# A change to a kernel

A Trainium2 kernel in raw Bass. Each change is traced through the code before it is run; then its result is given, and at the end why.

## The inputs

From the reference program:

~~~python
D_MODEL = 1024
BATCH = 1
SEQ = 256
DEPTH = 2
GRID_W = 64
CTX_LEN = 256
EPS = 1e-6
MIX_WIDTH = D_MODEL
FOURIER_WIDTH = MIX_WIDTH // 4
N_FOURIER_HEADS = 4
FOURIER_HEAD_DIM = FOURIER_WIDTH // N_FOURIER_HEADS
POOL_WIDTH = MIX_WIDTH // 4
POOL_WINDOWS = (2, 4, 8, 16)
POOL_GROUP_DIM = POOL_WIDTH // len(POOL_WINDOWS)
ATTN_WIDTH = MIX_WIDTH // 2
HEAD_DIM = 128
N_Q_HEADS = ATTN_WIDTH // HEAD_DIM
N_KV_HEADS = 2
Q_PER_KV = N_Q_HEADS // N_KV_HEADS
KV_WIDTH = N_KV_HEADS * HEAD_DIM
ROPE_HALF = HEAD_DIM // 2
ROPE_THETA = 10000.0
Q_BLOCK = 128
F_OFF = 0
P_OFF = F_OFF + FOURIER_WIDTH
Q_OFF = P_OFF + POOL_WIDTH
K_OFF = Q_OFF + ATTN_WIDTH
V_OFF = K_OFF + KV_WIDTH
IN_WIDTH = V_OFF + KV_WIDTH
N_EXPERTS = 16
EC_CAPACITY_FACTOR = 2
EXPERT_FF = D_MODEL
CHUNK = 64
D_RWKV = D_MODEL // 2
RWKV_HEAD = 64
RWKV_HEADS = D_RWKV // RWKV_HEAD
LORA_W = 64
LORA_A = 64
LORA_V = 32
LORA_G = 160
RWKV_GN_EPS = 64e-5
D_MLSTM = D_MODEL // 2
MLSTM_HEADS = 4
CONV_W = 4
def setup_inputs(seed=0):
    out = dict(first_inputs(seed))
    for name, value in second_inputs(seed + 1).items():
        if name != "x":
            out[name + "_2"] = value
    return out
def setup_inputs(seed=0):
    import zlib
    import numpy as np
    out = dict(_drawn_inputs(seed))
    spreads = {}
    factors = {'norm1_g': 6.621,
     'norm2_g': 4.078,
     'q_norm_g': 8.0,
     'k_norm_g': 8.0,
     'rw_w_up_2': 3.898,
     'rw_a0_2': 3.094,
     'rw_k_k_2': 197.382,
     'rw_gn_w_2': 58.832,
     'rw_gn_b_2': 129.879,
     'vres_bias_2': 200.0,
     'ml_conv_b_2': 8.0,
     'ml_i_bias_2': 200.0,
     'ml_norm_w_2': 52.93,
     'ffn1_norm_2': 8.0,
     'rw_k_a_2': 3.926,
     'rw_r_k_2': 4.021,
     'vres_down_2': 8.0,
     'vres_up_2': 8.0,
     'ffn2_norm_2': 8.0}
    for name, (base, spread) in spreads.items():
        noise = np.random.default_rng([zlib.crc32(name.encode()), seed]).standard_normal(out[name].shape)
        drawn = base * np.exp(spread * noise) if base else spread * noise
        out[name] = __import__('jax').numpy.asarray(drawn.astype(out[name].dtype))
    for name, factor in factors.items():
        out[name] = (out[name] * factor).astype(out[name].dtype)
    return out
~~~

## The kernel

This version passes the check below. Parts that the changes do not touch are left out, as marked.

~~~python
from contextlib import ExitStack
import numpy as np
import concourse.bass as bass
from concourse import mybir
F32 = mybir.dt.float32
ALU = mybir.AluOpType
ACT = mybir.ActivationFunctionType
AX = mybir.AxisListType
P = 128
D = 1024
KC = D // P
SEQ = 256
TT = SEQ // P
DEPTH = 2
NE = 16
# ... lines 16 to 23 left out
SPARE, MIXED, ONCE, ROOMY = 6, 7, 8, 9
# ... lines 25 to 28 left out
TILE = KC * 512
D_FF = 2816
FC = D_FF // P
CH = 64
ZC = 48
# ... lines 34 to 37 left out
    def at(self, n):
        return self.base + n
# ... lines 40 to 45 left out
    def settle(self):
        if self.order.count > 0:
            self.eng.wait_ge(self.order.h, self.order.count)
# ... lines 49 to 51 left out
class Core:
    def __init__(self, nc, ctx):
        self.nc = nc
        self.signals = []
        def sig(name):
            s = Signal(nc, ctx, name)
            self.signals.append(s)
            return s
        self.landed = [sig(f"weights_landed_{k}") for k in range(SLOTS + 4)]
        self.used = sig("weights_used")
# ... lines 62 to 64 left out
        self.pe2 = sig("down_products_ready")
        self.dve = sig("vector_ready")
        self.dve2 = sig("vector_copies_ready")
# ... lines 68 to 72 left out
        self.fresh = sig("residual_chunk_ready")
        self.scaled = sig("gained_chunk_ready")
# ... lines 75 to 79 left out
        self.linear = sig("gate_scaled")
        self.first = sig("conditioning_landed")
# ... lines 82 to 103 left out
        self.weighed = sig("head_weights_ready")
        self.headed = sig("head_products")
# ... lines 106 to 111 left out
        self.hturned = sig("heads_turned")
# ... lines 113 to 121 left out
        self.shared = sig("token_shares_ready")
# ... lines 123 to 126 left out
        self.given = sig("shares_turned_and_read")
# ... lines 128 to 141 left out
        self.banked = sig("output_bank_ready")
        self.mixed = sig("fourier_pool_products")
        self.mixread = sig("fourier_pool_products_read")
        self.formed = sig("pair_products_formed")
        self.masked = sig("pair_matrices_masked")
        self.flipped = sig("chunk_inputs_turned")
# ... lines 148 to 153 stand in the diff
    def end(self):
        for s in self.signals:
            s.base = s.count
    def mark(self, ins, s):
        ins.then_inc(s.h, 1)
        s.count += 1
    def load(self, eng, loads, signal=None):
        signal = self.loaded if signal is None else signal
        for place, src in loads:
            eng.dma_start(place, src).then_inc(signal.h, 16)
            signal.count += 16
    def all_loaded(self, eng):
        eng.wait_ge(self.loaded.h, self.loaded.count)
    def place_tiles(self, allowed, opened, shut):
        free, self.home, self.turn, self.due = list(range(SLOTS)) + opened[0], [], [], {}
        loads = [0] * len(self.places)
        for used in range(len(self.tiles) + 1):
# ... lines 171 to 183 left out
    def slot(self, n):
        return self.places[self.home[n]]
    def issue(self, sp, n):
        width, s = self.tiles[n]
        first = width // 2 if n in self.split else width
        sp.dma_start(self.slot(n)[:, 0:first], s[:, 0:first]).then_inc(self.landed[self.home[n]].h, 16)
        if first < width:
            sp.dma_start(self.slot(n)[:, first:width], s[:, first:width]).then_inc(self.rest.h, 16)
            self.rest.count += 16
    def follow(self, sp, n):
        for m in self.due.get(n + 1, ()):
            self.issue(sp, m)
    def refill(self, sp, n0, count):
        for n in range(n0, n0 + count):
            if n + 1 in self.due:
                sp.wait_ge(self.used.h, n + 1)
                self.follow(sp, n)
    def arrived(self, pe, n):
        pe.wait_ge(self.landed[self.home[n]].h, 16 * self.turn[n])
def bc(ap, axis, n):
    a = ap.unsqueeze(axis)
    shape = list(a.shape)
    shape[axis] = n
    return a.broadcast_to(shape)
class Arrays:
    pass
class Norm:
    def __init__(self, K, X, H, sq, gain, source, eps=EPS):
        self.K, self.X, self.H, self.sq, self.gain, self.source, self.eps = K, X, H, sq, gain, source, eps
        self.fresh, self.given = 0, 0
        self.sum, self.var, self.r = K.tmp[:, 0:SEQ], K.tmp[:, SEQ:2 * SEQ], K.tmp[:, 2 * SEQ:3 * SEQ]
# ... lines 215 to 221 stand in the diff
    def fresh_at(self, c):
        return self.K.fresh.at(c + 1 - self.fresh)
    def scaled_at(self, c):
        return self.K.scaled.at(c + 1 - self.given)
    def gained(self, v, c):
# ... lines 227 to 246 stand in the diff
                if c + 1 < KC and c + 1 >= self.fresh:
                    self.refresh(v, c + 1)
                self.gained(v, c)
        else:
            for c in range(KC):
                self.refresh(v, c)
            v.wait_ge(self.K.fresh.h, self.K.fresh.at(KC))
            for c in range(KC):
                self.gained(v, c)
    def scalar_head(self, a_):
        K = self.K
        for c in range(KC):
            a_.wait_ge(K.fresh.h, self.fresh_at(c))
            K.mark(a_.activation(self.sq[:, c, :], self.X[:, c, :], ACT.Square), K.squared)
    def vector_sum(self, v, st, here=True):
        K, sq = self.K, self.sq
# ... lines 263 to 267 left out
    def tensor_mean(self, pe, bank):
        K = self.K
        pe.wait_ge(K.summed.h, K.summed.at(1))
        K.mark(pe.matmul(K.PS[:, bank, 0:SEQ], K.ones, self.sum, start=True, stop=True), K.mean)
    def vector_turn(self, v, st, bank):
        K = self.K
# ... lines 274 to 277 left out
        K = self.K
# ... lines 279 to 282 left out
def ada_product(K, pe, sil, n, bank):
    w = K.slot(n).rearrange("p (k f) -> p k f", k=KC)
    for k in range(KC):
        q = 32 * (k % 4)
        m = pe.matmul(K.PS[q:q + 32, bank, :], sil[:, k, :], w[:, k, :], start=k < 4, stop=k >= 4,
                      skip_group_check=True, tile_position=(0, q))
# ... lines 289 to 296 left out
def heads_project_stage(K, R, H, n, ada, bias, gain, ga, sil, cT, squares, rows, groups, loads, zero, x, sizes, gains, sq, turned, stat, first):
    nc, n0, tiles = K.nc, K.eaten, len(groups)
    n1 = n0 + 4
# ... lines 300 to 302 left out
    halves = ((0, 4), (4, 8))
# ... lines 304 to 309 left out
    with nc.Block() as block:
        @block.sync
        def _(sp):
            K.refill(sp, n0, tiles + 4)
# ... lines 314 to 318 left out
        def made(eng, c):
            t, last, count = place_of[c]
            if last:
                eng.wait_ge(K.used.h, n1 + t + 1)
# ... lines 323 to 544 left out
    nc, n0 = K.nc, K.eaten
# ... lines 546 to 554 left out
        at = h * (q.shape[2] // P) + qt
# ... lines 556 to 638 left out
        def _(sp):
            K.refill(sp, n0, NA)
# ... lines 641 to 738 left out
def share(K, v, M, S, g):
    n = S * TT
    pick = M.Pg[g % 2][:, 0:n * P].rearrange("p (t e c) -> p t e c", e=4, c=CAP)
    K.mark(v.tensor_tensor(pick, pick, bc(M.aff[:, 0:n * NE].rearrange("p (t e) -> p t e", e=NE)[:, :, 4 * g:4 * g + 4], 3, CAP), ALU.mult), K.shared)
def mix_route_stage(K, mix, R, streams, ada, norm2, bias, sil, rows, wr, wr2, M):
    nc, n0, S = K.nc, K.eaten, streams
# ... lines 745 to 750 left out
    low = K.tmp[0:2, 112:112 + NE]
    top = K.tmp[0:S * NE, 160:192].rearrange("p (j m) -> p j m", m=8)
    work, place, code = (K.tmp[0:S * NE, 256 * j:256 * j + 256] for j in (1, 2, 3))
    idle = K.tmp[:, 128:129]
    LG, PR, TURN = K.PS[:, 6, :], K.PS[:, 7, :], 384
# ... lines 756 to 762 left out
        def _(sp):
            K.refill(sp, n0, 4)
# ... lines 765 to 931 left out
def moe_stage(K, M, R, ga, shift, gate, streams, layer, loads, squares):
    n0, S = K.eaten, streams
    hs, hT = M.hs, M.hT
    TURNED, GIVEN = 2, 6
# ... lines 936 to 947 left out
        g, part = (e - 5) // 4, (e - 5) % 4
# ... lines 949 to 954 left out
        def _(sp):
            K.refill(sp, n0, 6 * NE // 2)
            if loads:
                sp.wait_ge(K.chosen.h, K.chosen.at(2))
                K.load(sp, loads)
            K.refill(sp, n0 + 6 * NE // 2, 6 * NE // 2)
# ... lines 961 to 1130 left out
    at, out = 0, {}
# ... lines 1132 to 1140 left out
def block1(K, T, second_block, layers=DEPTH):
    nc, A = K.nc, K.work
    R = K.R.rearrange("p (k t) -> p k t", k=KC)
    H = K.H.rearrange("p (k t) -> p k t", k=KC)
# ... lines 1145 to 1147 left out
    K.ga2 = ga2
    for layer in range(layers):
        last = layer == DEPTH - 1
        n_out = SEQ if last else 2 * SEQ
        streams = n_out // SEQ
        vec = K.vec[:, layer * N_VEC1:(layer + 1) * N_VEC1]
# ... lines 1154 to 1162 left out
        scr = A[:, 10240:12288]
        W = {"dft_n": A[:, 12288:13312].rearrange("p (i s t) -> p i s t", i=2, s=2),
# ... lines 1165 to 1169 left out
        loads = [(W["dft_n"], T["dft_n"]), (W["pool_m"], T["pool_m"]),
# ... lines 1171 to 1195 left out
        M = Arrays()
# ... lines 1197 to 1207 left out
VEC2, N_VEC2 = columns([("ffn1", KC), ("mix", KC), ("mu", 15), ("w0", 4), ("a0", 4), ("k_k", 4), ("k_a", 4), ("r_k", 4), ("gn_w", 4),
                        ("gn_b", 4), ("vres_b", 4), ("conv_w", 32), ("conv_b", 8), ("ml_norm", 4), ("ffn2", KC), ("gates_b", 1),
                        ("final", KC)])
NH = 8
NM = 4
NCH = SEQ // CH
# ... lines 1214 to 1360 stand in the diff
MIX_ORDER = [4 * t + j for t in MIX_TILES for j in range(4)][:-1]
def mixer_stage(K, N, Z, QK, loads, A, vc, causal, VF, layer):
    nc, n0, H = K.nc, K.eaten, N.H
    last = len(MIX_ORDER) - 1
    FIRST = (4, 5, 6, 7)
    MEAN = 0
# ... lines 1367 to 1370 left out
    rows = slice(32, 32 + NM)
    one, f, n, lf, F_, g, _, em = (A.rows[rows, k * SEQ:(k + 1) * SEQ] for k in range(8))
    M = A.M[rows, :]
# ... lines 1374 to 1378 left out
    def made(eng, p):
        if p % 4 == 3 or p == last:
            eng.wait_ge(K.used.h, n0 + p // 4 + 1)
        else:
            eng.wait_ge(K.pe.h, K.pe.at(3 * (p // 4) + p % 4 + 1))
    with nc.Block() as block:
        @block.sync
        def _(sp):
            K.load(sp, loads)
            K.refill(sp, n0, len(MIX_TILES))
        @block.tensor
        def _(pe):
            def scores(h):
                if h >= 1:
                    pe.wait_ge(K.weighed.h, K.weighed.at(h))
# ... lines 1394 to 1400 left out
            def head_out(h):
                pe.wait_ge(K.weighed.h, K.weighed.at(h + 1))
# ... lines 1403 to 1411 left out
            for k in range(KC):
                pe.wait_ge(K.scaled.h, N.scaled_at(k))
# ... lines 1414 to 1743 left out
    nc, n0, R = K.nc, K.eaten, N.X
    with nc.Block() as block:
        @block.sync
        def _(sp):
            K.refill(sp, n0, 2)
        @block.tensor
        def _(pe):
            for t in range(2):
                K.arrived(pe, n0 + t)
                w = K.slot(n0 + t).rearrange("p (k f) -> p k f", k=KC)
                for j in range(4):
                    for k in range(KC):
                        m = pe.matmul(K.PS[:, 4 * t + j, 0:SEQ], w[:, k, j * P:(j + 1) * P], mix[:, k, :],
                                      start=k == 0, stop=k == KC - 1)
                    K.mark(m, K.pe if j < 3 else K.used)
        @block.vector
        def _(v):
            for c in range(KC):
                if c % 4 < 3:
                    v.wait_ge(K.pe.h, K.pe.at(3 * (c // 4) + c % 4 + 1))
                else:
                    v.wait_ge(K.used.h, n0 + c // 4 + 1)
                K.mark(v.tensor_tensor(R[:, c, :], K.PS[:, c, 0:SEQ], R[:, c, :], ALU.add), K.fresh)
                N.gained(v, c)
            v.wait_ge(K.scaled.h, K.scaled.at(KC))
        @block.scalar
        def _(a_):
            N.scalar_head(a_)
            a_.wait_ge(K.squared.h, K.squared.at(KC))
# ... lines 1773 to 1779 left out
        def _(v):
            st = Steps(v, K.dve_order)
            for c in range(N.fresh, KC):
                N.refresh(v, c)
            N.vector_turn(v, st, 4)
            v.wait_ge(K.fresh.h, N.fresh_at(KC - 1))
            N.ready(v)
            for c in range(KC):
                K.mark(v.scalar_tensor_tensor(out=N.H[:, c, :], in0=N.X[:, c, :], scalar=N.gain[:, c:c + 1], in1=N.r,
                                              op0=ALU.mult, op1=ALU.mult), K.dve)
        @block.scalar
        def _(a_):
            N.scalar_head(a_)
            N.scalar_root(a_)
        @block.tensor
        def _(pe):
            for c in range(KC):
                pe.wait_ge(K.squared.h, K.squared.at(c + 1))
                m = pe.matmul(K.PS[:, 4, 0:SEQ], K.ones, N.sq[:, c, :], start=c == 0, stop=c == KC - 1)
            K.mark(m, K.mean)
        @block.sync
        def _(sp):
            for i in range(PIECES):
                sp.wait_ge(K.dve.h, K.dve.at(per * (i + 1)))
                sp.dma_start(out[:, i * per:(i + 1) * per, :], N.H[:, i * per:(i + 1) * per, :]).then_inc(K.stored.h, 16)
            sp.wait_ge(K.stored.h, 16 * PIECES)
# ... lines 1806 to 1809 left out
    last = None
# ... lines 1811 to 1816 left out
    last = None
# ... lines 1818 to 1836 left out
            def turn(pair, a):
                for i in range(TT):
                    for c in range(4):
                        m = pe.transpose(K.PS[:, 2 * pair + i, c * P:(c + 1) * P], a[:, c, i * P:(i + 1) * P], K.ident)
                K.mark(m, K.flipped)
            def product(bank, a, b, g):
                for i in range(TT):
                    for p in range(4):
                        for c in (2 * i, 2 * i + 1):
                            o, u = slice((c % 2) * CH, (c % 2) * CH + CH), unit(c, 2 * p + g)
                            m = pe.matmul(K.PS[o, bank + g, (u % NH) * CH:(u % NH + 1) * CH], a[o, u, :], b[o, u, :],
                                          start=u % NH == 0, stop=c >= 2 and p == 3, skip_group_check=True)
                return m
# ... lines 1850 to 1967 left out
def recurrence_stage(K, XQ, R, RK, RB, Vt, Ktt, Btt, U, SA, S, Y, wend, sq, gn_w, gn_b, BON, G, YA, YB, H, r, gates, late, out):
    nc, n0 = K.nc, K.eaten
# ... lines 1970 to 1978 left out
    with nc.Block() as block:
        @block.sync
        def _(sp):
            K.refill(sp, n0, 3)
# ... lines 1983 to 1995 left out
            def gate(j):
                if j == 0:
                    K.arrived(pe, GATES)
                w = K.slot(GATES).rearrange("p (k f) -> p k f", k=KC)
                for k in range(KC):
                    m = pe.matmul(K.PS[:, LATE_BANKS[j], 0:SEQ], w[:, k, j * P:(j + 1) * P], H[:, k, :], start=k == 0, stop=k == KC - 1)
                K.mark(m, K.late if j < 3 else K.used)
# ... lines 2003 to 2076 left out
        def _(v):
# ... lines 2078 to 2144 left out
            v.wait_ge(K.hturned.h, K.hturned.at(1))
# ... lines 2146 to 2155 left out
            for j in range(KC):
                if j < KC - 1:
                    v.wait_ge(K.headed.h, K.headed.at(j + 1))
                else:
                    v.wait_ge(K.used.h, BRANCH + 1)
                K.mark(v.tensor_tensor(ga[:, j, :], K.PS[:, A_BANKS[j % 4], 0:SEQ], ga[:, j, :], ALU.mult), K.weighed)
                v.wait_ge(K.weighed.h, K.weighed.at(j + 1))
# ... lines 2163 to 2166 left out
def block2(K, T, layers=DEPTH):
    nc, m = K.nc, K.main
    chunks = "p (c t) -> p c t"
    X = m[:, 4096:6144].rearrange(chunks, c=KC)
    H = m[:, 0:2048].rearrange(chunks, c=KC)
    Z = m[:, 6144:6144 + ZC * SEQ].rearrange(chunks, c=ZC)
    F0 = 6144 + ZC * SEQ
# ... lines 2174 to 2176 left out
        return a.rearrange(chunks, c=4)
# ... lines 2178 to 2182 left out
    vec = K.vec
    def vc(name):
        at, w = VEC2[name]
        return vec[:, at:at + w]
    K.strict, K.incl, K.heads64 = K.const("strict", CONST2), K.const("incl", CONST2), K.const("heads64", CONST2)
    K.ident, K.ones = K.const("ident", CONST2), K.const("ones", CONST2)
    causal = K.const("causal", CONST2).rearrange("p (i t) -> p i t", i=TT)
    H2 = m[:, 2048:4096].rearrange(chunks, c=KC)
# ... lines 2191 to 2201 stand in the diff
        a.wa, a.gu, a.gu2, a.G = aux[:, 0:512], aux[:, 512:1024], aux[:, 1024:1536], c4(aux[:, 1536:2560])
        a.vd, a.vu = aux[:, 2560:2816].rearrange("p (k f) -> p k f", k=KC), aux[:, 2816:3328]
        a.low, a.M = aux[:, 3328:3584], aux[:, 3584:3840]
        a.rows = m[:, F0 + 1032:F0 + 3080]
        a.VT = m[:, F0:F0 + 1032].rearrange("p (i h d) -> p i h d", i=TT, h=NM)
        a.hv = m[:, F0 + 1032:F0 + 2064].rearrange("p (i h d) -> p i h d", i=TT, h=NM)
        a.D = m[:, F0 + 2064:F0 + 3088].rearrange("p (b i t) -> p b i t", b=2, i=TT)
# ... lines 2209 to 2218 left out
        loads = [(K.const("keep", CONST2), T["consts2"][:, CONST2["keep"][0]:])] if layer == 0 else []
# ... lines 2220 to 2233 left out
        S = Z[:, 12, :].rearrange("p (a v) -> p a v", a=4)
        recurrence_stage(K, c4(z2), c4(z0), mat(z5), mat(f2), tok(e0), tok(e1), tok(s2), tok(z1), tok(z4), S, tok(d0), wend, z3,
                         vc("gn_w"), vc("gn_b"), c4(f1), a.G, c4(z0), Z[:, 15:19, :], H, mixed.r, Z[:, 31:47, :],
# ... lines 2237 to 2246 stand in the diff
    L = DEPTH
    w, mu = I["w_in_2"], I["shift_mu_2"]
    z = np.zeros((L, D, 1), w.dtype)
# ... lines 2250 to 2255 left out
    first = [(0, 1536), (1536, 1664), (1664, 1792), (1792, 1824)]
# ... lines 2257 to 2270 left out
        T[n] = c(I[n + "_2"])
    T["br_a"], T["br_b"] = col_tiles(I["br_a_2"], D)[:, 0], col_tiles(I["br_b_2"], D)[:, 0]
    T["mix_out"] = col_tiles(I["w_out_2"])
def build_tiles(K, T, layers1=DEPTH, layers2=DEPTH):
    for layer in range(layers1):
# ... lines 2276 to 2281 left out
        for e in range(1, NE):
            K.tiles += gu[e] + dn[e - 1]
        K.tiles += dn[NE - 1]
# ... lines 2285 to 2294 stand in the diff
        K.tiles += [(TILE, T["mix_out"][layer, t]) for t in range(2)]
        K.tiles += ffn(T["f2_in"], T["f2_out"])
WORK = 16896
# ... lines 2298 to 2300 left out
def program(nc, *args, layers1=DEPTH, layers2=DEPTH):
    T = dict(zip(INS, args[:-1]))
    out = args[-1]
    with ExitStack() as ctx:
        K = Core(nc, ctx)
# ... lines 2306 to 2308 left out
        main = sb("main", 4096 + 4096 + WORK)
        K.R = main[:, 0:4096]
        K.H = main[:, 4096:8192]
        K.work = main[:, 8192:8192 + WORK]
        K.HW = main[:, 4096:4096 + 8192]
        K.main = main[:, :]
        shared = sb("constants", N_CONST2 + 3840)
        consts, spare = shared[:, 0:N_CONST2], N_CONST2 + 3840 - TILE
        assert N_CONST1 <= spare
        K.vec = sb("vectors", max(DEPTH * N_VEC1, N_VEC2))[:, :]
        K.small = sb("small", 384)[:, :]
        K.tmp = sb("tmp", 1024)[:, :]
        K.sil = sb("conditioning", 256)[:, :]
        K.aux = shared[:, N_CONST2:N_CONST2 + 3840]
        K.places = [ring[:, TILE * s:TILE * (s + 1)] for s in range(SLOTS)] + [shared[:, spare:spare + TILE], K.work[:, MIX:MIX + TILE], K.H, K.work[:, ROOM:ROOM + TILE]]
        K.PS = ctx.enter_context(nc.psum_tensor("banks", [P, 8, 512], F32))[:, :, :]
# ... lines 2325 to 2327 left out
        K.ident, K.ones, K.rotT, K.pick, K.dft_d = (const(n) for n in ("ident", "ones", "rotT", "pick", "dft_d"))
        K.cos, K.sin, K.iota = const("cos"), const("sin"), const("iota")
        K.const = const
        build_tiles(K, T, layers1, layers2)
        block = layers1 * TILES1
        def allowed(n):
            more = [SPARE] if n < block else []
# ... lines 2335 to 2338 left out
        K.out = out
        with nc.Block() as block:
            @block.sync
            def _(sp):
                K.load(sp, [(K.tmp[:, 0:16], T["cT"]), (consts[:, 0:N_CONST1], T["consts1"]),
                            (K.vec[:, 0:DEPTH * N_VEC1].rearrange("p (l c) -> p l c", l=DEPTH), T["vec1"].rearrange("l p c -> p l c"))], K.first)
                R = K.R.rearrange("p (k t) -> p k t", k=KC)
                K.load(sp, [(R[:, :, 0:SEQ], T["xT"]), (R[:, :, SEQ:], T["ctxT"])], K.tokens)
                K.follow(sp, -1)
        K.end()
        keep, _ = CONST2["keep"]
# ... lines 2350 to 2389 left out
    for g, win in enumerate((2, 4, 8, 16)):
# ... lines 2391 to 2395 left out
def host_layout(np, I):
# ... lines 2397 to 2399 left out
    def col_tiles(w, width=512):
        *L, k, n = w.shape
        w = w.reshape(*L, k // P, P, n // width, width)
        r = len(L)
# ... lines 2404 to 2411 stand in the diff
    T = {}
    T["xT"] = c(I["x"][0].reshape(SEQ, KC, P).transpose(2, 1, 0))
    T["ctxT"] = c(I["ctx"][0].reshape(SEQ, KC, P).transpose(2, 1, 0))
# ... lines 2415 to 2420 left out
        T[name] = col_tiles(I[name])
    pair = [I[name].reshape(DEPTH, NE, 2, 4, P, 2, 512) for name in ("w_gate", "w_up")]
# ... lines 2423 to 2441 left out
~~~

## The check

Each version is built for the chip and then run in the instruction-level simulator with its race detector on. The run must end, and the outputs must be finite and agree with the reference within bounds. A version can fail by a data race, a semaphore race, a deadlock, NaN or inf, wrong values, a read of memory that it has not written, or a refusal by the build. The simulator fills memory that was never written with NaN and refuses most reads of bytes that still belong to an earlier tile.

## Change 1, to the kernel above

~~~diff
--- before.py
+++ after.py
@@ -148,6 +148,13 @@
         self.flipread = sig("chunk_inputs_read")
         self.inverse = sig("inverse_products")
         self.inverseT = sig("inverse_transpose_products")
+        self.mingled = sig("weight_differences_ready")
+        self.smade = sig("token_sums_ready")
+        self.copied = sig("partial_products_copied")
+        self.joined = sig("products_joined")
+        self.hread = sig("turned_hidden_read")
+        self.summed_out = sig("down_sums_complete")
+        self.turned_out = sig("down_sums_turned")
         self.split = set()
         self.tiles = []
         self.eaten = 0
@@ -215,7 +222,8 @@
     def refresh(self, v, c):
         K, x = self.K, self.X[:, c, :]
         if self.source == "products":
-            p = K.PS[:, c // 2, (c % 2) * SEQ:(c % 2 + 1) * SEQ]
+            p = K.PS[:, 2 * (c // 4):2 * (c // 4) + 2, (c % 4) * P:(c % 4 + 1) * P]
+            x = x.rearrange("p (i t) -> p i t", i=TT)
             K.mark(v.scalar_tensor_tensor(out=x, in0=p, scalar=0.5, in1=x, op0=ALU.mult, op1=ALU.add), K.fresh)
         else:
             K.mark(v.tensor_copy(x, self.source[:, c, :]), K.fresh)
@@ -227,20 +235,17 @@
         K = self.K
         v.wait_ge(K.fresh.h, self.fresh_at(c))
         K.mark(v.tensor_scalar(self.H[:, c, :], self.X[:, c, :], self.gain[:, c:c + 1], None, ALU.mult), K.scaled)
-    def vector_early(self, v, gains):
+    def vector_early(self, v):
+        for c in range(4):
+            self.refresh(v, c)
+        v.wait_ge(self.K.fresh.h, self.K.fresh.count)
+        self.fresh, self.given = 4, 0
+    def vector_gained(self, v):
         K = self.K
-        v.wait_ge(K.banked.h, K.banked.at(1))
-        self.refresh(v, 0)
-        self.refresh(v, 1)
-        v.wait_ge(K.fresh.h, K.fresh.count)
-        for c in range(2 if gains else 0):
+        for c in range(2):
             K.mark(v.tensor_scalar(self.H[:, c, :], self.X[:, c, :], self.gain[:, c:c + 1], None, ALU.mult), K.scaled)
-        v.wait_ge(K.banked.h, K.banked.at(2))
-        self.refresh(v, 2)
-        v.wait_ge(K.fresh.h, K.fresh.count)
-        self.fresh, self.given = 3, 2 if gains else 0
-        if gains:
-            v.wait_ge(K.scaled.h, K.scaled.count)
+        v.wait_ge(K.scaled.h, K.scaled.count)
+        self.given = 2
     def vector_head(self, v):
         if self.source == "products":
             for c in range(self.given, KC):
@@ -1214,147 +1219,332 @@
 GN_EPS = 64e-5
 ML_EPS = 1e-5
 EXP_M_HALF = float(np.exp(-0.5))
-def ffn_stage(K, N, scr, headed, following, gains, loads=()):
+def ffn_stage(K, N, B, headed, following, gains, loads=()):
     nc, n0, STEPS, H = K.nc, K.eaten, FC // 2, N.H
-    hid = scr[:, 0:3 * 512].rearrange("p (b c t) -> p b c t", b=3, c=2)
-    sg = scr[:, 1536:2048].rearrange("p (c t) -> p c t", c=2)
-    up = scr[:, 2048:2560].rearrange("p (c t) -> p c t", c=2)
-    BODY = 3
-    LOOPS = (STEPS - 2) // BODY
-    MEAN = 6
+    n1 = n0 + STEPS
+    MEAN, TURNED, SIDE = 6, 0, 2
+    MEAN_AT = 2 if headed else 4
+    M1, M7, M6, M2, M5, M4, M3 = range(7)
+    BANK = {M1: 4, M2: 5, M6: 6, M7: 7, M4: 1, M5: 3, M3: 2}
+    LATE = STEPS - 3
+    Hn, S, hid, low, ends = B.Hn, B.S, B.hid, B.low, B.ends
+    t0, t1 = slice(0, P), slice(P, 2 * P)
+    m1s, m7s, qs, q5s = (B.mid[:, i, :] for i in range(4))
+    def blocks(n):
+        w = K.slot(n).rearrange("p (k h f) -> p k h f", k=KC, h=2)
+        return w[:, 0:4, 0, :], w[:, 0:4, 1, :], w[:, 4:KC, 0, :], w[:, 4:KC, 1, :]
+    def rows(u):
+        w = K.slot(n1 + u)[:, 0:2 * D].rearrange("p (c f) -> p c f", c=2)
+        return w[:, 0, 0:512], w[:, 0, 512:1024], w[:, 1, 0:512], w[:, 1, 512:1024]
+    def sums(u, i):
+        return B.shares[0][:, i, u, :] if u < 5 else B.shares[1][:, i, u - 5, :]
+    def main(j):
+        return K.PS[:, 1 if j % 2 else 3, 0:SEQ]
+    def other(j):
+        return K.PS[:, 1 if j % 2 else 3, SEQ:2 * SEQ]
+    def side(j):
+        return K.PS[:, SIDE, (j % 2) * SEQ:(j % 2 + 1) * SEQ]
+    def formed(j, product):
+        return K.formed.at(6 * (j - 1) + product + 1)
+    def joined(j, i):
+        return K.joined.at(3 * (j - 1) + i)
+    def copied(j, i):
+        return K.copied.at(4 * (j - 1) + i)
+    def hidden(j, i):
+        return K.dve.at(2 + 2 * (j - 1) + i)
+    def weighed(n, i):
+        return K.mingled.at(4 * (n - n0 - 1) + i)
     with nc.Block() as block:
-        def first_hidden(pe, n):
-            K.arrived(pe, n)
-            w = K.slot(n).rearrange("p (k g f) -> p k g f", k=KC, g=2)
-            for k in range(KC):
-                if not headed:
-                    pe.wait_ge(K.scaled.h, N.scaled_at(k))
-                for c in range(2):
-                    for g in range(2):
-                        m = pe.matmul(K.PS[:, 4 + c, g * SEQ:(g + 1) * SEQ], w[:, k, g, c * P:(c + 1) * P], H[:, k, :],
-                                      start=g + k == 0, stop=g == 1 and k == KC - 1, skip_group_check=True)
-                    if k == KC - 1:
-                        m.then_inc(K.pe.h, 1)
-                if k == KC - 3:
-                    N.tensor_mean(pe, MEAN)
-        def hidden(pe, j, n, wait):
-            wait(n)
-            w = K.slot(n).rearrange("p (k g f) -> p k g f", k=KC, g=2)
-            for c in range(2):
-                pe.wait_ge(K.dve.h, K.dve.at(0) + 2 * (j - 1) + c + 1)
-                for g in range(2):
-                    for k in range(KC):
-                        m = pe.matmul(K.PS[:, 4 + c, g * SEQ:(g + 1) * SEQ], w[:, k, g, c * P:(c + 1) * P], H[:, k, :],
-                                      start=g + k == 0, stop=g == 1 and k == KC - 1, skip_group_check=True)
-                m.then_inc(K.pe.h, 1)
-        def add(pe, j, b, n, wait, first=False, last=False):
-            wait(n)
-            w = K.slot(n).rearrange("p (c f) -> p c f", c=4)[:, 0:2, :]
-            for c in range(2):
-                pe.wait_ge(K.dve.h, K.dve.at(0) + 2 * j + c + 1)
-                for o in range(KC):
-                    m = pe.matmul(K.PS[:, o // 2, (o % 2) * SEQ:(o % 2 + 1) * SEQ], w[:, c, o * P:(o + 1) * P], hid[:, b, c, :],
-                                  start=first and c == 0 and o % 2 == 0, stop=last and c == 1 and o % 2 == 1,
-                                  skip_group_check=True)
-                    if last and c == 1 and o in (1, 3):
-                        K.mark(m, K.banked)
-            m.then_inc(K.pe2.h, 1)
+        @block.sync
+        def _(sp):
+            K.load(sp, loads)
+            K.refill(sp, n0, 2 * STEPS)
         @block.tensor
         def _(pe):
-            def plain(n):
+            def first_hidden():
+                K.arrived(pe, n0)
+                w = K.slot(n0).rearrange("p (k h g f) -> p k h g f", k=KC, h=2, g=2)
+                for k in range(KC):
+                    if not headed:
+                        pe.wait_ge(K.scaled.h, N.scaled_at(k))
+                    for c in range(2):
+                        for g in range(2):
+                            m = pe.matmul(K.PS[:, 4 + c, g * SEQ:(g + 1) * SEQ], w[:, k, c, g, :], H[:, k, :],
+                                          start=g + k == 0, stop=g == 1 and k == KC - 1, skip_group_check=True)
+                        if k == KC - 1:
+                            K.mark(m, K.used if c == 1 else K.pe)
+                    if k == MEAN_AT:
+                        N.tensor_mean(pe, MEAN)
+            def product(out, a, t, b, begin, end):
+                for k in range(4):
+                    m = pe.matmul(out, a[:, k, t], b[:, k, :], start=begin and k == 0, stop=end and k == 3, skip_group_check=True)
+                return m
+            def turn(j):
+                pe.wait_ge(K.dve.h, hidden(j, 2))
+                if j > 1:
+                    pe.wait_ge(K.hread.h, K.hread.at(j - 1))
+                for place, i in enumerate((0, 2, 3, 1)):
+                    m = pe.transpose(K.PS[:, TURNED, place * P:(place + 1) * P], low[:, j % 2, i, :], K.ident)
+                K.mark(m, K.hturned)
+            def step(j):
+                n = n0 + j
+                b11, b12, b21, b22 = blocks(n)
+                T = B.T[:, j % 2]
                 K.arrived(pe, n)
-            first_hidden(pe, n0)
-            hidden(pe, 1, n0 + 1, plain)
-            add(pe, 0, 0, n0 + 2, plain, first=True)
-            with pe.Fori(0, LOOPS) as i:
-                def looped(n):
-                    pe.wait_ge(K.landed[K.home[n]].h, 16 * i + 16 * K.turn[n])
-                for b in range(BODY):
-                    n = n0 + 3 + 2 * b
-                    hidden(pe, BODY * i + b + 2, n, looped)
-                    add(pe, BODY * i + b + 1, (b + 1) % 3, n + 1, looped)
-            add(pe, STEPS - 1, (STEPS - 1) % 3, n0 + 2 * STEPS - 1, plain, last=True)
-            pe.wait_ge(K.pe2.h, K.pe2.at(STEPS))
-            pe.sem_inc(K.used.h, 2 * STEPS)
-        @block.sync
-        def _(sp):
-            def hidden_used(j):
-                sp.wait_ge(K.pe.h, 2 * j + K.pe.at(2))
-            def add_used(j):
-                sp.wait_ge(K.pe2.h, 1 * j + K.pe2.at(1))
-            K.load(sp, loads)
-            hidden_used(0)
-            K.follow(sp, n0)
-            hidden_used(1)
-            K.follow(sp, n0 + 1)
-            add_used(0)
-            K.follow(sp, n0 + 2)
-            win, wout = K.ffn_src
-            with sp.Fori(0, LOOPS - 1) as i:
-                for b in range(BODY):
-                    hidden_used(BODY * i + b + 2)
-                    sp.dma_start(K.slot(n0 + 3 + 2 * b), win[bass.ds(BODY * i + b + 5, 1), :, :]
-                                 .rearrange("o p f -> p (o f)")).then_inc(K.landed[K.home[n0 + 3 + 2 * b]].h, 16)
-                    add_used(BODY * i + b + 1)
-                    sp.dma_start(K.slot(n0 + 4 + 2 * b)[:, 0:2 * D], wout[bass.ds(BODY * i + b + 4, 1), :, :]
-                                 .rearrange("o p f -> p (o f)")).then_inc(K.landed[K.home[n0 + 4 + 2 * b]].h, 16)
-            n = n0 + 3 + 2 * BODY * (LOOPS - 1)
-            for j in range(2 + BODY * (LOOPS - 1), STEPS):
-                hidden_used(j)
-                K.follow(sp, n)
-                add_used(j - 1)
-                K.follow(sp, n + 1)
-                n += 2
-            add_used(STEPS - 1)
-            K.follow(sp, n)
-        def silu(a_, j):
-            for c in range(2):
-                a_.wait_ge(K.linear.h, 2 * j + K.linear.at(c + 1))
-                a_.activation(sg[:, c, :], sg[:, c, :], ACT.Silu).then_inc(K.act.h, 1)
+                if j == 1:
+                    pe.wait_ge(K.smade.h, K.smade.at(2))
+                if j > 2:
+                    pe.wait_ge(K.dve.h, hidden(j - 2, 2))
+                K.mark(product(main(j), Hn[:, 0:4], t0, b11, True, False), K.formed)
+                pe.wait_ge(K.mingled.h, weighed(n, 1))
+                if j == 1:
+                    pe.wait_ge(K.smade.h, K.smade.at(3))
+                K.mark(product(other(j), S[:, 2], t0, T[:, 0], False, False), K.formed)
+                if j > 1:
+                    turn(j - 1)
+                pe.wait_ge(K.mingled.h, weighed(n, 3))
+                if j == 1:
+                    pe.wait_ge(K.smade.h, K.smade.at(6))
+                pe.wait_ge(K.copied.h, copied(j, 1))
+                K.mark(product(main(j), S[:, 1], t0, T[:, 1], False, False), K.formed)
+                if j > 2:
+                    pe.wait_ge(K.joined.h, joined(j - 2, 1))
+                K.mark(product(side(j), Hn[:, 4:KC], t0, b21, True, True), K.formed)
+                pe.wait_ge(K.copied.h, copied(j, 3))
+                K.mark(product(main(j), S[:, 0], t0, b12, False, False), K.formed)
+                pe.wait_ge(K.mingled.h, weighed(n, 4))
+                K.mark(product(other(j), Hn[:, 4:KC], t1, T[:, 2], False, True), K.formed)
+                pe.wait_ge(K.copied.h, copied(j, 4))
+                K.mark(product(main(j), S[:, 3], t0, b22, False, True), K.used)
+            def add(u, i):
+                b11, b12, b21, b22 = rows(u)
+                T, n = B.TO[:, u % 3], n1 + u
+                if i == M1:
+                    K.arrived(pe, n)
+                    if u == 5:
+                        pe.wait_ge(K.shared.h, K.shared.at(8))
+                    a, b = hid[:, 2 * u, t0], b11
+                elif i == M2:
+                    a, b = hid[:, 2 * u + 1, t0], b21
+                elif i == M6:
+                    pe.wait_ge(K.mingled.h, weighed(n, 4))
+                    if u == 0:
+                        pe.wait_ge(K.shared.h, K.shared.at(4))
+                    a, b = sums(u, 1), T[:, 1, :]
+                elif i == M7:
+                    a, b = sums(u, 2), T[:, 0, :]
+                elif i == M4:
+                    if u == 0:
+                        pe.wait_ge(K.joined.h, joined(STEPS - 1, 3))
+                    a, b = hid[:, 2 * u + 1, t1], T[:, 2, :]
+                elif i == M5:
+                    if u == 0:
+                        pe.wait_ge(K.dve.h, hidden(STEPS - 1, 2))
+                    a, b = sums(u, 0), b12
+                else:
+                    a, b = sums(u, 3), b22
+                return pe.matmul(K.PS[:, BANK[i], :], a, b, start=u == 0, stop=u == STEPS - 1, skip_group_check=True)
+            def turn_out(i, bank):
+                pe.wait_ge(K.banked.h, K.banked.at(i))
+                for c in range(4):
+                    m = pe.transpose(K.PS[:, bank, c * P:(c + 1) * P], ends[:, 2 + i, c * P:(c + 1) * P], K.ident)
+                K.mark(m, K.turned_out)
+            first_hidden()
+            for j in range(1, STEPS):
+                step(j)
+            for u in range(LATE):
+                for i in (M1, M2, M6, M7, M4, M5, M3):
+                    m = add(u, i)
+                K.mark(m, K.used)
+                if u == 0:
+                    turn(STEPS - 1)
+            for i in (M1, M2, M6, M7, M4, M5, M3):
+                for u in range(LATE, STEPS):
+                    m = add(u, i)
+                if i != M3:
+                    K.mark(m, K.summed_out)
+                if i == M7:
+                    pe.wait_ge(K.hread.h, K.hread.at(STEPS - 1))
+                    turn_out(1, 0)
+                if i == M5:
+                    turn_out(2, 1)
+            m.then_inc(K.used.h, 3)
+            K.used.count += 3
+            turn_out(3, 3)
+            turn_out(4, 2)
         @block.scalar
         def _(a_):
+            def copy(j, out, src, product):
+                a_.wait_ge(K.formed.h, formed(j, product))
+                K.mark(a_.activation(out, src, ACT.Copy), K.copied)
+            def read_turned(j):
+                a_.wait_ge(K.hturned.h, K.hturned.at(j))
+                K.mark(a_.activation(hid[:, 2 * j:2 * j + 2, :], K.PS[:, TURNED, :].rearrange("p (c t) -> p c t", c=2), ACT.Copy), K.hread)
             if not headed:
                 N.scalar_head(a_)
             N.scalar_root(a_)
-            silu(a_, 0)
-            silu(a_, 1)
-            with a_.Fori(0, LOOPS) as i:
-                for b in range(BODY):
-                    silu(a_, BODY * i + b + 2)
+            for j in range(1, STEPS):
+                if j > 1:
+                    a_.wait_ge(K.joined.h, joined(j - 1, 2))
+                copy(j, m1s, main(j), M1)
+                copy(j, m7s, other(j), M7)
+                if j > 1:
+                    a_.wait_ge(K.joined.h, joined(j - 1, 3))
+                copy(j, qs, main(j), M6)
+                if j > 1:
+                    read_turned(j - 1)
+                copy(j, q5s, main(j), M5)
+                if j == 1:
+                    for c in range(2):
+                        a_.wait_ge(K.linear.h, K.linear.at(2 * c + 1))
+                        K.mark(a_.activation(B.sg0[:, c, :], B.sg0[:, c, :], ACT.Silu), K.act)
+                a_.wait_ge(K.joined.h, joined(j, 3))
+                if j > 1:
+                    a_.wait_ge(K.dve.h, hidden(j - 1, 1))
+                K.mark(a_.activation(B.sg[:, 0:3, :], B.cs[:, :, t0], ACT.Silu), K.act)
+                a_.wait_ge(K.used.h, n0 + j + 1)
+                if j > 1:
+                    a_.wait_ge(K.dve.h, hidden(j - 1, 2))
+                K.mark(a_.activation(B.sg[:, 3, :], main(j)[:, t0], ACT.Silu), K.act)
+            read_turned(STEPS - 1)
+            a_.wait_ge(K.summed_out.h, K.summed_out.at(1))
+            K.mark(a_.activation(ends[:, 0, :], K.PS[:, BANK[M1], :], ACT.Copy), K.copied)
             if loads:
                 K.all_loaded(a_)
-        def gate(v, j, b):
-            for c in range(2):
-                v.wait_ge(K.pe.h, 2 * j + K.pe.at(c + 1))
-                v.tensor_tensor(sg[:, c, :], K.PS[:, 4 + c, 0:SEQ], N.r, ALU.mult).then_inc(K.linear.h, 1)
-                v.tensor_tensor(up[:, c, :], K.PS[:, 4 + c, SEQ:2 * SEQ], N.r, ALU.mult).then_inc(K.dve2.h, 1)
-                v.wait_ge(K.dve2.h, 2 * j + K.dve2.at(c + 1))
-                v.wait_ge(K.act.h, 2 * j + K.act.at(c + 1))
-                v.tensor_tensor(hid[:, b, c, :], up[:, c, :], sg[:, c, :], ALU.mult).then_inc(K.dve.h, 1)
+            a_.wait_ge(K.copied.h, K.copied.at(4 * (STEPS - 1) + 1))
         @block.vector
         def _(v):
             st = Steps(v, K.dve_order)
+            def difference(out, a, b):
+                K.mark(v.tensor_tensor(out, a, b, ALU.subtract), K.mingled)
+            def settle():
+                v.wait_ge(K.mingled.h, K.mingled.count)
+            def mingle_begin(n, parts, T):
+                b11, b12, b21, b22 = parts
+                K.arrived(v, n)
+                difference(T[:, 0], b22, b12)
+                difference(b12, b12, b11)
+            def mingle_end(n, parts, T):
+                b11, b12, b21, b22 = parts
+                settle()
+                difference(T[:, 1], b22, b12)
+                settle()
+                difference(T[:, 2], b21, T[:, 1])
+            def mingle(j):
+                parts = blocks(n0 + j), B.T[:, j % 2]
+                if j > 2:
+                    v.wait_ge(K.used.h, n0 + j - 1)
+                mingle_begin(n0 + j, *parts)
+                mingle_end(n0 + j, *parts)
+            def mingle_out(u):
+                parts = rows(u), B.TO[:, u % 3]
+                if u > 2:
+                    v.wait_ge(K.used.h, n1 + u - 2)
+                mingle_begin(n1 + u, *parts)
+                mingle_end(n1 + u, *parts)
+            def share(part, a, b):
+                pair = hid[:, 2 * a:2 * b, :].rearrange("p (u c) t -> p u c t", c=2)
+                a11, a12, a21, a22 = pair[:, :, 0, t0], pair[:, :, 1, t0], pair[:, :, 0, t1], pair[:, :, 1, t1]
+                out = B.shares[part]
+                K.mark(v.tensor_tensor(out[:, 0], a21, a22, ALU.add), K.shared)
+                K.mark(v.tensor_tensor(out[:, 2], a11, a21, ALU.subtract), K.shared)
+                v.wait_ge(K.shared.h, K.shared.at(4 * part + 1))
+                K.mark(v.tensor_tensor(out[:, 1], out[:, 0], a11, ALU.subtract), K.shared)
+                v.wait_ge(K.shared.h, K.shared.at(4 * part + 3))
+                K.mark(v.tensor_tensor(out[:, 3], a12, out[:, 1], ALU.subtract), K.shared)
+            def join(j):
+                v.wait_ge(K.formed.h, formed(j, M2))
+                v.wait_ge(K.copied.h, copied(j, 1))
+                if j > 1:
+                    v.wait_ge(K.dve.h, hidden(j - 1, 1))
+                K.mark(v.tensor_tensor(B.cs[:, 0, :], m1s, side(j), ALU.add), K.joined)
+            def finish(j):
+                v.wait_ge(K.copied.h, copied(j, 4))
+                K.mark(v.tensor_tensor(B.cs[:, 1, :], q5s, m7s, ALU.add), K.joined)
+                v.wait_ge(K.formed.h, formed(j, M4))
+                K.mark(v.tensor_tensor(B.cs[:, 2, :], qs, other(j), ALU.add), K.joined)
+                v.wait_ge(K.act.h, K.act.at(2 + 2 * (j - 1) + 1))
+                if j > 2:
+                    v.wait_ge(K.hturned.h, K.hturned.at(j - 2))
+                v.wait_ge(K.joined.h, joined(j, 3))
+                K.mark(v.tensor_tensor(low[:, j % 2, 0:3, :], B.cs[:, :, t1], B.sg[:, 0:3, :], ALU.mult), K.dve)
+                v.wait_ge(K.act.h, K.act.at(2 + 2 * (j - 1) + 2))
+                v.wait_ge(K.used.h, n0 + j + 1)
+                K.mark(v.tensor_tensor(low[:, j % 2, 3, :], main(j)[:, t1], B.sg[:, 3, :], ALU.mult), K.dve)
+            def gate_begin():
+                for c in range(2):
+                    if c == 0:
+                        v.wait_ge(K.pe.h, K.pe.at(1))
+                    else:
+                        v.wait_ge(K.used.h, n0 + 1)
+                    K.mark(v.tensor_tensor(B.sg0[:, c, :], K.PS[:, 4 + c, 0:SEQ], N.r, ALU.mult), K.linear)
+                    K.mark(v.tensor_tensor(B.up0[:, c, :], K.PS[:, 4 + c, SEQ:2 * SEQ], N.r, ALU.mult), K.linear)
+            def gate_end():
+                for c in range(2):
+                    v.wait_ge(K.act.h, K.act.at(c + 1))
+                    v.wait_ge(K.linear.h, K.linear.at(2 * c + 2))
+                    K.mark(v.tensor_tensor(hid[:, c, :], B.up0[:, c, :], B.sg0[:, c, :], ALU.mult), K.dve)
+            def combine(out, a, b, signal):
+                K.mark(v.tensor_tensor(out, a, b, ALU.add), signal)
             if not headed:
                 N.vector_head(v)
             N.vector_sum(v, st, here=not headed)
+            first = blocks(n0 + 1), B.T[:, 1]
+            mingle_begin(n0 + 1, *first)
             N.vector_turn(v, st, MEAN)
             N.ready(v)
-            gate(v, 0, 0)
-            gate(v, 1, 1)
-            with v.Fori(0, LOOPS) as i:
-                for b in range(BODY):
-                    gate(v, BODY * i + b + 2, (b + 2) % 3)
-            if loads:
-                K.all_loaded(v)
-            following.vector_early(v, gains)
-    K.pe.count += 2 * STEPS
-    K.pe2.count += STEPS
-    K.act.count += 2 * STEPS
-    K.dve.count += 2 * STEPS
-    K.dve2.count += 2 * STEPS
-    K.linear.count += 2 * STEPS
+            for b in range(2):
+                K.mark(v.tensor_tensor(Hn[:, 4 * b:4 * b + 4, :], H[:, 4 * b:4 * b + 4, :], bc(N.r, 1, 4), ALU.mult), K.smade)
+            v.wait_ge(K.smade.h, K.smade.at(2))
+            K.mark(v.tensor_tensor(S[:, 2], Hn[:, 0:4, t0], Hn[:, 0:4, t1], ALU.subtract), K.smade)
+            K.mark(v.tensor_tensor(S[:, 0], Hn[:, 0:4, t1], Hn[:, 4:KC, t1], ALU.add), K.smade)
+            v.wait_ge(K.smade.h, K.smade.at(4))
+            K.mark(v.tensor_tensor(S[:, 1], S[:, 0], Hn[:, 0:4, t0], ALU.subtract), K.smade)
+            v.wait_ge(K.smade.h, K.smade.at(5))
+            K.mark(v.tensor_tensor(S[:, 3], Hn[:, 4:KC, t0], S[:, 1], ALU.subtract), K.smade)
+            mingle_end(n0 + 1, *first)
+            gate_begin()
+            for j in range(1, STEPS):
+                if j > 1 and j + 1 < STEPS:
+                    mingle(j + 1)
+                if j == STEPS - 1:
+                    mingle_out(0)
+                    v.wait_ge(K.used.h, n0 + STEPS - 1)
+                    share(0, 0, 5)
+                join(j)
+                if j == 1:
+                    mingle(2)
+                    gate_end()
+                finish(j)
+            mingle_out(1)
+            v.wait_ge(K.used.h, n0 + STEPS)
+            v.wait_ge(K.hread.h, K.hread.at(STEPS - 1))
+            share(1, 5, STEPS)
+            for u in range(2, STEPS):
+                mingle_out(u)
+            m1, q, u3, c11, c21, c22, c12 = (ends[:, i, :] for i in range(7))
+            v.wait_ge(K.copied.h, K.copied.at(4 * (STEPS - 1) + 1))
+            v.wait_ge(K.summed_out.h, K.summed_out.at(2))
+            combine(c11, m1, K.PS[:, BANK[M2], :], K.banked)
+            v.wait_ge(K.summed_out.h, K.summed_out.at(3))
+            st(v.tensor_tensor(q, m1, K.PS[:, BANK[M6], :], ALU.add))
+            v.wait_ge(K.summed_out.h, K.summed_out.at(4))
+            st(v.tensor_tensor(u3, q, K.PS[:, BANK[M7], :], ALU.add))
+            v.wait_ge(K.summed_out.h, K.summed_out.at(5))
+            combine(c21, u3, K.PS[:, BANK[M4], :], K.banked)
+            v.wait_ge(K.summed_out.h, K.summed_out.at(6))
+            combine(c22, u3, K.PS[:, BANK[M5], :], K.banked)
+            st(v.tensor_tensor(q, q, K.PS[:, BANK[M5], :], ALU.add))
+            v.wait_ge(K.turned_out.h, K.turned_out.at(2))
+            following.vector_early(v)
+            v.wait_ge(K.used.h, n1 + STEPS)
+            combine(c12, q, K.PS[:, BANK[M3], :], K.banked)
+            if gains:
+                if loads:
+                    K.all_loaded(v)
+                following.vector_gained(v)
+            v.wait_ge(K.turned_out.h, K.turned_out.at(4))
     K.eaten += 2 * STEPS
-    K.used.count += 2 * STEPS
     K.end()
 MIX_TILES = (3, 4, 5, 6, 7, 0, 1, 2, 9, 10, 11)
 MIX_LATE = 8
@@ -2191,11 +2381,25 @@
     sq = Z[:, 40:48, :]
     def norm(name, source, h=H):
         return Norm(K, X, h, sq, vc(name), source)
+    def buffers(Hn):
+        B, aux = Arrays(), K.aux
+        halves = "p (i u t) -> p i u t"
+        B.Hn = Hn.rearrange(chunks, c=KC)
+        B.S = aux[:, 0:2048].rearrange("p (i k t) -> p i k t", i=4, k=4)
+        B.mid, B.cs = aux[:, 2048:3072].rearrange(chunks, c=4), aux[:, 3072:3840].rearrange(chunks, c=3)
+        B.ends = aux[:, 0:3584].rearrange(chunks, c=7)
+        B.T = m[:, 6144:12288].rearrange("p (b i k f) -> p b i k f", b=2, i=3, k=4)
+        B.shares = [m[:, 9216:9216 + 2560].rearrange(halves, i=4, u=5), m[:, 6144:9216].rearrange(halves, i=4, u=6)]
+        B.TO = m[:, 12288:16896].rearrange("p (b i f) -> p b i f", b=3, i=3)
+        B.sg = m[:, 16896:17408].rearrange(chunks, c=4)
+        B.low = m[:, 17408:18432].rearrange("p (b i f) -> p b i f", b=2, i=4)
+        B.hid = m[:, F0:F0 + FC * SEQ].rearrange(chunks, c=FC)
+        B.sg0, B.up0 = B.hid[:, FC - 4:FC - 2, :], B.hid[:, FC - 2:FC, :]
+        return B
     ahead = norm("ffn1", K.R.rearrange("p (k t) -> p k t", k=KC)[:, :, 0:SEQ])
     for layer in range(layers):
-        K.ffn_src = (T["f1_in"][layer], T["f1_out"][layer])
         mixed = norm("mix", "products")
-        ffn_stage(K, ahead, m[:, F0:F0 + 2560], False, mixed, True)
+        ffn_stage(K, ahead, buffers(m[:, 2048:4096]), False, mixed, True)
         QK = m[:, 2048:4096].rearrange(chunks, c=8)
         aux = K.aux
         a = Arrays()
@@ -2237,10 +2441,9 @@
                          [4 * MIX_LATE + j - 31 for j in range(4)], H)
         second = norm("ffn2", None, H2)
         out_stage(K, H, second)
-        K.ffn_src = (T["f2_in"][layer], T["f2_out"][layer])
         more = layer + 1 < layers
         ahead = norm("ffn1" if more else "final", "products")
-        ffn_stage(K, second, m[:, F0:F0 + 2560], True, ahead, more, [(vec[:, 0:N_VEC2], T["vec2"][layer + 1])] if more else [])
+        ffn_stage(K, second, buffers(m[:, 0:2048]), True, ahead, more, [(vec[:, 0:N_VEC2], T["vec2"][layer + 1])] if more else [])
     final_stage(K, ahead, K.out)
 def host_layout2(np, I, T, fm, col_tiles, ffn_tiles, row_tiles):
     c = np.ascontiguousarray
@@ -2285,10 +2488,7 @@
         K.split.add(len(K.tiles) - 1)
     for layer in range(layers2):
         def ffn(win, wout):
-            t = [(TILE, win[layer, 0])]
-            for j in range(1, FC // 2):
-                t += [(TILE, win[layer, j]), (2 * D, wout[layer, j - 1])]
-            return t + [(2 * D, wout[layer, FC // 2 - 1])]
+            return [(TILE, win[layer, j]) for j in range(FC // 2)] + [(2 * D, wout[layer, j]) for j in range(FC // 2)]
         K.tiles += ffn(T["f1_in"], T["f1_out"])
         K.tiles += [(TILE, T["mix_in"][layer, t]) for t in MIX_TILES]
         K.tiles += [(TILE, T["br_b"][layer]), (TILE, T["mix_in"][layer, MIX_LATE]), (TILE, T["br_a"][layer])]
@@ -2404,8 +2604,8 @@
         return c(w.transpose(*range(r), r + 2, r + 1, r, r + 3)).reshape(*L, n // width, P, (k // P) * width)
     def ffn_tiles(w):
         L, k, _ = w.shape
-        w = w.reshape(L, k // P, P, 2, D_FF // 256, 256)
-        return c(w.transpose(0, 4, 2, 1, 3, 5)).reshape(L, D_FF // 256, P, TILE)
+        w = w.reshape(L, k // P, P, 2, D_FF // 256, 2, P)
+        return c(w.transpose(0, 4, 2, 1, 5, 3, 6)).reshape(L, D_FF // 256, P, TILE)
     def row_tiles(w):
         L, k, n = w.shape
         return c(w.reshape(L, k // 256, 2, P, n).transpose(0, 1, 3, 2, 4)).reshape(L, k // 256, P, 2 * n)
~~~

### Trace

1. Inventory, in diff order.
- Core gains seven signals: `mingled`, `smade`, `copied`, `joined`, `hread`, `summed_out`, `turned_out`.
- `refresh` for "products" reads a two-bank view, banks 2*(c//4) and the next, 128 columns from each.
- `vector_early` is split into refresh of chunks 0-3, and `vector_gained`, which gains chunks 0-1.
- `ffn_stage` is replaced by a seven-product scheme. Up projection: banks 1, 3 (main/other halves), 2 (side), 0 (turned), 4-5 for step 0, 6 for the mean. Down projection: banks 4,5,6,7,1,3,2, then transposes into banks 0,1,3,2.
- `buffers` lays out Hn, S, mid, cs, ends, T, shares, TO, sg, low, hid.
- Calls, the tile order and `ffn_tiles` change to match.

2. Algebra. Is the seven-product form right? `difference(T[:, 0], b22, b12)`, then b12 becomes b12-b11, T1 = b22-b12+b11, T2 = b21-T1. S0 = A21+A22, S2 = A11-A21, S1 = S0-A11, S3 = A12-S1. C11 = M1+M2; C12 = M1+M6+M5+M3; C21 = M1+M6+M7+M4 with M4 = A22*(b21-T1), the sign already folded in; C22 = M1+M6+M7+M5. In `join`, cs0 = m1s+side; in `finish`, cs1 = q5s+m7s (C22), cs2 = qs+other (C21); and main ends as C12. All match.

3. Layout. `ffn_tiles` transposes to (L, j, P, kc, c, g, p), so half h is c and its 256 columns are gate then up. `B.cs[:, :, t0]` is gate and t1 is up. `turn` places low 0,2,3,1 = C11, C21, C12, C22, giving (c0,t0),(c0,t1),(c1,t0),(c1,t1), which is what `hid[:, 2*j:2*j+2]` viewed as (c t) needs.

4. Written bits. M1 uses start=True and clears the bits of its bank; M7 into columns 256:512 uses start False and so overwrites. M6, M5 and M3 accumulate on M1, and M4 on M7. The side product starts a fresh group each step; the other half is already complete, and clearing bits keeps its data. Values hold.

5. Space. T is 2*3*4*256 = 6144 words, 6144..12288. TO is 3*3*512 = 4608, 12288..16896. sg ends at 17408 and low at 18432 = F0. hid takes 22*256 = 5632, ending at 24064 under 25088. S 2048 + mid 1024 + cs 768 = 3840, exactly aux. sg0/up0 are hid chunks 18-21, rewritten only by turned steps 9 and 10, while gate_end is in step 1. It all fits.

6. Shares over T. `share(0, 0, 5)` writes 9216..11776, inside T[:,1], after `v.wait_ge(K.used.h, n0 + STEPS - 1)` = n0+10, which covers step 9, the last odd reader. Step 10 uses T[:,0] at 6144..9216, and share(1) waits n0+11. It needs hid 0..9: joining step 9's low depended on turn(7), whose ACT copy is older, and the pair 0..4 is older still; PE issued turns through 8 by then. Hid pairs 1..4 were copied by ACT before `copied(9,4)`, which `finish(9)` waited for. Ordered.

7. Waits in the step loop. j=1: M1 needs smade 2; M7 needs mingled 1 and smade 3 (S2); M6 needs mingled 3, smade 6, copied 1; M2 has no wait; M5 needs copied 3; M4 needs mingled 4; M3 needs copied 4. DVE `join(1)` follows M2, then mingle(2), gate_end, finish(1). ACT reaches the step-0 silu after q5s, which needs only M5. No cycle appears. Middle, j=5: main bank 1 is reused after `hidden(3, 2)`; turn(4) waits dve for step 4 and hread 3. Last, j=10: `mingle_out(0)` touches TO and tile n1, whose load needs only earlier `used`; the slot plan is in omitted lines.

8. Same-bank overlap. `copy(j, m1s, main(j), M1)` waits only for M1, while PE goes on to M7 in the other half of that bank. Similarly ACT copies q5s while PE writes M4, and DVE reads side(j-1) while PE writes side(j), guarded only by joined(j-2,1). Does any line separate the engines? None printed does. The Trainium skill's PSUM page says two engines on one bank and quadrant at once collide, disjoint columns included. That is a hazard on the chip; whether this detector works by bank or by byte is not shown, so byte-level overlap is sought next.

9. Down sums. On PE, summed_out marks M1=1, M2=2, M6=3, M7=4, M4=5, M5=6. `banked` marks c11=1, c21=2, c22=3, c12=4. `turn_out(1, 0)` writes bank 0 after hread 10, its last reader. `turn_out(2, 1)` writes bank 1 after banked 2; bank 1 holds M4, read only by c21. `turn_out(4, 2)` writes bank 2 after banked 4; M3's only reader is c12. These three close.

10. `turn_out(3, 3)` writes all of `K.PS[:, 3, 0:512]`. BANK[M5] is 3. Who reads bank 3 on DVE? First `combine(c22, u3, K.PS[:, BANK[M5], :], K.banked)`, which raises banked to 3. Then `st(v.tensor_tensor(q, q, K.PS[:, BANK[M5], :], ALU.add))`, a second read of the same 512 columns. PE waits only `K.banked.at(3)`, raised by the first reader's completion.

11. Does anything else hold PE back? Between M5 and turn_out(3,3) PE runs turn_out(2,1) (banked 2) and three M3 matmuls, with no wait. `st` counts on dve_order, which PE never waits for here. DVE's later banked 4 comes after turn_out(3,3) in PE order. So the write of bank 3 and the second read are unordered. If the transpose wins, q takes transposed c22 and C12 is wrong.

12. Remaining end. vector_early waits turned_out 2 and reads banks 0 and 1; c12 waits used n1+11, raised by `then_inc(K.used.h, 3)`, with 8 earlier marks: 8+3 = 11. The final wait turned_out 4 can be met. ends overlays S and mid (0..2048 and beyond); ACT writes ends[0] after summed_out 1, and PE's S reads are long past. No hang.

13. Weighing. Algebra, layout, space and progress hold. The certain fault is the write-after-read on PSUM bank 3 between PE's third output transpose and DVE's second use of M5, with same-bank overlaps beside it in every step. Both are race findings and come before any comparison of values. The forecast is that the race detector stops this version.

Verdict before the run: it fails with a data race (chance of passing: 7 in 100).

### Result

The version failed with a data race.

~~~text
PsumBankConflict: PSUM bank conflict (core 0): Activation READ(banks) and the earlier PE WRITE(banks) both use PSUM bank 1, partitions 0-31, and nothing orders them: the earlier instruction is PE instruction #3268 and engine Activation is only synchronized with PE instructions through #3264.
Prior Instruction I-6784 :  PE Matmult out=[dt.float32@banks_set+768:[[4096, 128], [1, 256]]] in=[dt.float32@main_set+9984:[[25088, 128], [1, 256]], dt.float32@constants_set+3136:[[5568, 128], [1, 128]]] start_tensor_calc=False stop_tensor_calc=False tile_size=(128, 128) tile_position=(0, 0)  update:S[pair_products_formed]++1
Current Instruction I-7346 : ACT Activation wait:S[pair_products_formed]>=1 out=[dt.float32@constants_set+3776:[[5568, 128], [1, 256]]] in=[dt.float32@banks_set+512:[[4096, 128], [1, 256]], 0, 1, 0] func=ActivationFunctionType.Copy  update:S[partial_products_copied]++1
~~~

## Trying a fix

Step 8 found it: ACT, synchronised through PE #3264 (M1), copies main(1) from bank 1 while M7 (#3268) writes columns 256:512. Each half needs its own bank; 6 and 7 serve, with M6 waiting for the last reader. Step 10's double read of bank 3 is mended too.

~~~diff
--- before.py
+++ after.py
@@ -1242,5 +1242,5 @@
         return K.PS[:, 1 if j % 2 else 3, 0:SEQ]
     def other(j):
-        return K.PS[:, 1 if j % 2 else 3, SEQ:2 * SEQ]
+        return K.PS[:, 7 if j % 2 else 6, 0:SEQ]
     def side(j):
         return K.PS[:, SIDE, (j % 2) * SEQ:(j % 2 + 1) * SEQ]
@@ -1300,5 +1300,5 @@
                 if j == 1:
                     pe.wait_ge(K.smade.h, K.smade.at(3))
-                K.mark(product(other(j), S[:, 2], t0, T[:, 0], False, False), K.formed)
+                K.mark(product(other(j), S[:, 2], t0, T[:, 0], True, False), K.formed)
                 if j > 1:
                     turn(j - 1)
@@ -1331,4 +1331,5 @@
                     if u == 0:
                         pe.wait_ge(K.shared.h, K.shared.at(4))
+                        pe.wait_ge(K.joined.h, joined(STEPS - 1, 3))
                     a, b = sums(u, 1), T[:, 1, :]
                 elif i == M7:
@@ -1534,6 +1535,6 @@
             combine(c21, u3, K.PS[:, BANK[M4], :], K.banked)
             v.wait_ge(K.summed_out.h, K.summed_out.at(6))
+            st(v.tensor_tensor(q, q, K.PS[:, BANK[M5], :], ALU.add))
             combine(c22, u3, K.PS[:, BANK[M5], :], K.banked)
-            st(v.tensor_tensor(q, q, K.PS[:, BANK[M5], :], ALU.add))
             v.wait_ge(K.turned_out.h, K.turned_out.at(2))
             following.vector_early(v)
~~~

Main and other no longer share a bank. Bank 6's mean is read before `smade` 2, and M7 now starts its own group. The side bank is already ordered by `turn(j - 1)`, which waits for `hidden(j - 1, 2)`. Down product M6 waits for `joined(10, 3)`, which needs only products already issued. Both reads of bank 3 precede banked 3, and no count changes. The left-out slot plan and norm helpers remain the main risk, so a pass is likely. Chance of passing: 77 in 100.

The patched version passed the check.

The run confirms that the edits together satisfy the check, though the patched version was not run on a chip. The patch cures the fault. "Each half needs its own bank" is too strong: waits on ACT's and DVE's reads would also do. It gives up overlap of the first down products M6 and M7 with the part of `finish(10)` up to `joined(10, 3)`, and leaves down product M4's wait redundant. The swap at bank 3 was not tested alone. That the mean is read before `smade` 2 rests partly on left-out lines.

## Why change 1 failed

The rule is the one in the Trainium skill's PSUM page: two engines on one bank and quadrant at once collide, even at disjoint columns. The page says colliding reads mostly return wrong data and the run ends with status 1004, so a chip would be harmed whenever the two overlap in time. Before the change the up projection used banks 4 and 5: PE signalled `K.pe` only after both halves of one were complete, and rewrote that bank only after waiting for DVE's `K.dve`.

The trace in hindsight. The forecast was right. Step 8 names the reported pair, but step 13 ranks another fault first.

Step 13, "The certain fault is the write-after-read on PSUM bank 3": the reported conflict is M7 against the m1s copy in bank 1, already in step 1.

Step 8, "guarded only by joined(j-2,1)": for j > 1 PE also waits in `turn(j - 1)` for `hidden(j - 1, 2)`, which DVE marks after its read of `side(j-1)`. That order still protects bank 2 in the patched version.

Step 8's doubt about bank or byte is settled: by bank. The bank 3 fault of steps 10 and 11 holds in the code, though no run reported it; the patched version lacks it, computing `q` before the `c22` that raises `banked` to 3.

To carry over. When two products share a PSUM bank and quadrant in separate column ranges, check that every read of one by another engine either finishes before TensorE starts the other or begins after the other is complete. A mark on the first product alone does not order the second. To forecast which of several such overlaps is reported, begin with the one that the program meets first; the later ones are still faults.
